# A change to a kernel

A Trainium2 kernel in raw Bass. Each change is traced through the code before it is run; then its result is given, and at the end why.

## The inputs

From the reference program:

~~~python
D_MODEL = 1024
BATCH = 1
SEQ = 256
DEPTH = 2
GRID_W = 64
CTX_LEN = 256
N_MIXERS = 2
MIXER_ATTN = 0
MIXER_POOL = 1
N_HEADS = 8
HEAD_DIM = 64
V_DIM = 2 * HEAD_DIM
QK_WIDTH = N_HEADS * 2 * HEAD_DIM
V_WIDTH = N_HEADS * V_DIM
ROPE_BASE = 10000.0
ROPE_PAIRS_PER_AXIS = HEAD_DIM // 4
POOL_WINDOWS = (2, 4, 8, 16)
N_POOL_GROUPS = len(POOL_WINDOWS)
POOL_GROUP = D_MODEL // N_POOL_GROUPS
D_FF = -(-8 * D_MODEL // (3 * 256)) * 256
Q_BLOCK = 128
ALPHA = (2.0 * DEPTH) ** 0.25
BETA = (8.0 * DEPTH) ** -0.25
LN_EPS = 1e-5
N_MOD = 6
N_ATTN_LAYERS = (DEPTH + 1) // 2
N_POOL_LAYERS = DEPTH // 2
DEPTH_2 = 1
NORM_EPS = 1e-6
REL_BUCKETS = 32
REL_MAX_DIST = 2048
A_HEADS = 8
A_IDX_HEADS = 4
A_IDX_DIM = 64
A_TOPK_MAX = 256
B_HEADS = 8
B_KV_HEADS = 2
B_GROUP = B_HEADS // B_KV_HEADS
B_CMP_LEN = 32
B_CMP_STRIDE = 16
B_SEL_LEN = 64
B_SEL_TOPK_MAX = 16
B_WINDOW = 512
B_Q_BLOCK = 64
C_GROUPS = ((128, 1), (512, 4), (2048, 16))
C_HEADS_PER_GROUP = 4
C_PAD = 2048
def setup_inputs(seed=0):
    out = dict(first_inputs(seed))
    for name, value in second_inputs(seed + 1).items():
        if name != "x":
            out[name + "_2"] = value
    return out
def setup_inputs(seed=0):
    import zlib
    import numpy as np
    out = dict(_drawn_inputs(seed))
    spreads = {}
    factors = {'b_mod': 4.26,
     'attn_lambda': 8.0,
     'attn_subln_g': 22.889,
     'pool_scale': 20.444,
     'qk_norm_g_2': 3.462}
    for name, (base, spread) in spreads.items():
        noise = np.random.default_rng([zlib.crc32(name.encode()), seed]).standard_normal(out[name].shape)
        drawn = base * np.exp(spread * noise) if base else spread * noise
        out[name] = jnp.asarray(drawn.astype(out[name].dtype))
    for name, factor in factors.items():
        out[name] = (out[name] * factor).astype(out[name].dtype)
    return out
~~~

## The kernel

This version passes the check below. Parts that the changes do not touch are left out, as marked.

~~~python
from contextlib import ExitStack
import numpy as np
import concourse.bass as bass
from concourse import mybir
F32 = mybir.dt.float32
F32R = mybir.dt.float32r
ALU = mybir.AluOpType
ACT = mybir.ActivationFunctionType
AX = mybir.AxisListType.X
P = 128
SEQ = 256
TT = SEQ // P
D = 1024
KC = D // P
NB = 512
PK = 4
HEADS = 8
HD = 64
# ... lines 19 to 32 left out
BQ, BKC, BVC, BKS, BVS, BKW, BVW, BG = 964, 1476, 1604, 1732, 1860, 1988, 2116, 2244
# ... lines 34 to 39 left out
N_CMP = (SEQ - CMP_LEN) // CMP_STRIDE + 1
# ... lines 41 to 48 left out
Z_SQUARES = [(0, 1, SS_AK), (256, 2, SS_KS), (128, 2, SS_KW), (0, 8, SS_BQ), (0, 8, SS_CQ), (0, 8, SS_CQ + 8),
# ... lines 50 to 54 left out
RING = 4
PARTS = 2
# ... lines 57 to 66 left out
def shape_constants():
    t = np.arange(SEQ)
    inv = np.power(np.float32(10000.0), -np.arange(16, dtype=np.float32) / np.float32(16))
    row = np.repeat(np.arange(SEQ // GRID_W, dtype=np.float32), GRID_W)
    col = np.tile(np.arange(GRID_W, dtype=np.float32), SEQ // GRID_W)
    ang = np.concatenate([row[:, None] * inv, col[:, None] * inv], axis=-1).astype(np.float32)
# ... lines 73 to 79 stand in the diff
    cmp_mask = np.where(cend[None, :] <= t[:, None], 0.0, NEG).reshape(TT, P, N_CMP)
    cmp_mask = cmp_mask.transpose(1, 0, 2).reshape(P, -1)
    table = np.concatenate([np.eye(P), rope_cos, causal, cmp_mask], axis=1).astype(np.float32)
    d = SEQ - 1 - np.arange(SROW)
    n = np.maximum(d, 0)
    exact = BUCKETS // 2
    nf = np.maximum(n, 1).astype(np.float32)
    large = exact + (np.log(nf / np.float32(exact)) / np.float32(np.log(MAX_DIST / exact))
                     * np.float32(BUCKETS - exact)).astype(np.int32)
    bucket = np.where(n < exact, n, np.minimum(large, BUCKETS - 1))
    onehot = ((bucket[None, :] == np.arange(BUCKETS)[:, None]) & (d >= 0)).astype(np.float32)
    rowmask = np.zeros((REL_HEADS, SROW), np.float32)
# ... lines 92 to 94 left out
    pool = np.zeros((len(POOL_WINDOWS), SEQ, SEQ), np.float32)
    for g, w in enumerate(POOL_WINDOWS):
        lo, hi = np.clip(t - w // 2, 0, SEQ), np.clip(t + w - w // 2, 0, SEQ)
        inside = (t[:, None] >= lo[None, :]) & (t[:, None] < hi[None, :])
        pool[g] = inside / (hi - lo)[None, :].astype(np.float32) - np.eye(SEQ)
# ... lines 100 to 106 stand in the diff
    out = []
    def add(key, w, kg, chunks, lo, hi, at=None):
        at = kg * PK if at is None else at
        src = w[at * P:(at + chunks) * P, lo:hi].rearrange("(c p) n -> p c n", p=P)
        out.append((key, [(src, 0, hi - lo)], chunks, hi - lo))
    def ffn(name, w_in, w_out):
# ... lines 113 to 118 left out
        for kg, (lo, hi) in enumerate(OUT_GROUPS):
            if hi - lo <= PK // 2:
                add((name + "_out", 0, kg), w_out, kg, hi - lo, 0, 2 * NB, lo)
            else:
                for nb in range(2):
                    add((name + "_out", nb, kg), w_out, kg, hi - lo, nb * NB, nb * NB + NB, lo)
    for nb, kg in QKV_ORDER:
        add(("qkv", nb, kg), a["attn_w_qkv"][0], kg, PK, nb * NB, nb * NB + NB)
    for kg in range(2):
        for nb in range(2):
            add(("wo", nb, kg), a["attn_w_o"][0], kg, PK, nb * NB, nb * NB + NB)
# ... lines 130 to 140 left out
    for kind, nb, br, kg in DENSE:
# ... lines 142 to 144 left out
        elif kind == "mix":
            lo = MIX + br * D + nb * NB
            add(key, w_in, kg, PK, lo, lo + NB)
        else:
            add(key, branch[br], 0, 2 if br == 2 else 4, nb * NB, nb * NB + NB)
    for kg in range(2):
        for nb in range(2):
            add(("w_out", nb, kg), a["w_out_2"][0], kg, PK, nb * NB, nb * NB + NB)
    ffn("ffn2", a["w_ffn_in_2"][0], a["w_ffn_out_2"][0])
    return out
def build(nc, a, out, scratch):
    panels = w_panels(a)
    panel_at = {key: i for i, (key, *_) in enumerate(panels)}
    with ExitStack() as ctx:
        def sb(name, cols, parts=P):
            return ctx.enter_context(nc.sbuf_tensor(name, [parts, cols], F32))
        def sem(name):
            return ctx.enter_context(nc.semaphore(name))
        def v3(ap, a_):
            return ap.rearrange("p (a b) -> p a b", a=a_)
        def parts(name, cols_, stack=ctx):
            return [stack.enter_context(nc.sbuf_tensor(f"{name}_{x}", [P, cols_], F32R)) for x in ("hi", "lo")]
        with ExitStack() as shared:
            ring_lo = [shared.enter_context(nc.sbuf_tensor(f"ring_lo{i}", [P, PK * NB], F32R)) for i in range(RING)]
        ring = [sb(f"ring{i}", PK * NB) for i in range(RING)]
        w_hi_buf = [ctx.enter_context(nc.sbuf_tensor(f"w_hi{i}", [P, PK * NB], F32R)) for i in range(PARTS)]
# ... lines 171 to 177 left out
        big = sb("big", 16384)
# ... lines 179 to 190 left out
        neghalf = sb("neghalf", 24)
# ... lines 192 to 196 left out
        modacc_raw = sb("modacc", MODS * NB)
        modacc = v3(modacc_raw[:], MODS)
        tmp = v3(sb("tmp", 2 * NB)[:], 2)
        small = sb("small", 368)
# ... lines 201 to 204 left out
        gates = small[:, 320:368].rearrange("p (t h g) -> p t h g", t=TT, h=8)
        srow = sb("srow", SROW, REL_HEADS)
        posT = sb("posT", 32)
        lam = sb("lam", 8)
# ... lines 209 to 215 stand in the diff
        whole = v3(big[:, 6144:10240], KC)
        lat_whole = v3(big[:, 6144:6144 + KC * SEQ], KC)
        shift_sums = v3(big[:, 11264:13312], KC)
        pool_m = v3(big[:, 13312:15360], TT * 4)
        pscale = big[:, 15360:16384]
        pooledT = v3(big[:, 2048:4096], KC)
        modring = [v3(aux[:, 4096 * i:4096 * i + 4096], KC) for i in range(MODS)]
        modhalf = [v3(aux[:, 4096 * i:4096 * i + 4096], KC // 2) for i in range(MODS)]
        g1row, g2row = aux[:, 8192:9216], aux[:, 9216:10240]
# ... lines 225 to 230 stand in the diff
        ft = v3(big[:, TT * ZW:TT * ZW + 28 * SEQ], 28)
        bias = v3(aux[:, 0:REL_HEADS * SEQ], REL_HEADS)
        masked_bias = [v3(aux[:, 8 * SEQ:8 * SEQ + 8 * P], 8), v3(aux[:, 12 * SEQ:20 * SEQ], 8)]
        kdup = aux[:, 7168:9728].rearrange("p (t b n) -> p t b n", t=TT, b=10)
        y_flat = y_tok.rearrange("p t n -> p (t n)")
        lbuf = [aux[:, 9216:9216 + SLOT], aux[:, 9216 + SLOT:9216 + 2 * SLOT], y_flat[:, 0:SLOT]]
        lbuf_a = [lbuf[0][:, 0:NB], lbuf[1][:, 0:NB], lbuf[0][:, NB:2 * NB]]
        gated_part = [lbuf[0][:, 2 * NB:3 * NB], lbuf[1][:, NB:2 * NB]]
        score = [tmp[:, 0, 0:128], tmp[:, 0, 128:384]]
        work = [tmp[:, 1, 0:128], tmp[:, 1, 128:384]]
        selmask = [aux[:, 7168:7296], aux[:, 7296:7552]]
        pT = [aux[:, 7680 + NB * i:7680 + NB * i + NB] for i in range(3)] + \
             [modacc_raw[:, NB:2 * NB], y_flat[:, SLOT:SLOT + NB]]
        z_sq = v3(aux[:, 11264:12288], TT)
        rel = v3(aux[:, 10240:10240 + 4 * SEQ], 4)
        v_spread = modacc_raw[:, 0:NB].rearrange("p (g h n) -> p g h n", g=2, h=4)
        cmp_probs = tmp[:, :, 384:512]
# ... lines 248 to 256 left out
        colsrc, possrc, oh_sb, rm_sb, rel_sb = (
            big[0:N_COLS, 0:P], big[0:32, 128:256], big[0:32, 256:640], big[0:REL_HEADS, 640:1024],
            big[0:32, 1024:1024 + REL_HEADS])
        lam_in = v3(big[:, 1100:1356], 4)
        lnsrc = big[0:8 * KC, 1356:1356 + P]
        banks_raw = ctx.enter_context(nc.psum_tensor("bank", [P, 8 * NB], F32))
        psum = [banks_raw[:, NB * i:NB * i + NB] for i in range(8)]
        filled = [sem(f"bank_filled{i}") for i in range(8)]
        emptied = [sem(f"bank_emptied{i}") for i in range(8)]
        w_landed = [sem(f"w_landed{i}") for i in range(RING)]
        w_used = sem("w_used")
        w_hi, w_lo, w_lo_mix, h_hi = sem("w_hi_by_act"), sem("w_lo_by_dve"), sem("mix_lo_by_pool"), sem("h_hi_done")
        odd_whole = sem("odd_chunks_whole")
        w_hi_first = sem("w_hi_first_by_dve")
        mod_landed = [sem(f"mod_landed{i}") for i in range(MODS)]
        mod_acc = sem("mod_acc")
# ... lines 273 to 278 stand in the diff
        rows_landed, poolm_landed, psc_landed = sem("rows_landed"), sem("pool_m_landed"), sem("pscale_landed")
        srow_done, srow_stored, bias_landed = sem("srow_done"), sem("srow_stored"), sem("bias_landed")
        consts_done, csil_done = sem("consts_done"), sem("csil_done")
        dve_step = sem("dve_step")
        rope_done, x_done, g1_used, g2_used, ln_used = (
            sem("rope_done"), sem("x_done"), sem("g1_used"), sem("g2_used"), sem("ln_rows_used"))
        var_done, rstd_done = sem("var_done"), sem("rstd_done")
        nmax_done, probs_done, o_done = sem("nmax_done"), sem("probs_done"), sem("o_done")
        sq_done, x_gained, mix_done = sem("sq_done"), sem("x_gained"), sem("mix_done")
        x_second = sem("x_second_tile")
        ssq_done, y_centred, xn_first = sem("x_squares_done"), sem("y_centred_by_act"), sem("xn_first_tile")
        mean_done = sem("first_tile_mean")
        xn_done, dup_done, k_normed = sem("xn_done"), sem("dup_done"), sem("k_normed")
        z_sq_used = sem("z_squares_used")
        xc_done, ckd_done = sem("xc_done"), sem("ckd_done")
        rel_used, l_done, exp2_done, p_done = (
            sem("rel_used"), sem("logits_done"), sem("exp2_done"), sem("p_done"))
        cmp_l_done, cmp_exp_done, cmp_p_done, spread_done, v_spread_done = (
            sem("cmp_logits_done"), sem("cmp_exp_done"), sem("cmp_p_done"), sem("spread_done"), sem("v_spread_done"))
        out_stored = sem("out_stored")
# ... lines 299 to 315 left out
        uses, where = [0] * 8, {}
        POOLS = {"gemm": (0, 1, 2, 3, 4, 5), "misc": (6, 7), "z": (0, 1, 2, 3), "side": (4, 5, 6, 7), "unit": (0, 1, 4, 5, 6), "mix": (2, 3), "O2": (7,),
# ... lines 318 to 320 left out
        def turned(stage, ch):
# ... lines 322 to 324 left out
        def result(eng, key):
            b, n = where[key]
            eng.wait_ge(filled[b], n)
            return psum[b]
        def empties(ins, key):
            ins.then_inc(emptied[where[key][0]], 1)
        def wait_emptied(eng, key):
            b, n = where[key]
            eng.wait_ge(emptied[b], n)
        def landings(i):
            return sum(len(panels[j][1]) for j in range(i % RING, i + 1, RING))
        lo_by_pool = [key[0] == "mix" for key, *_ in panels]
        split_panels = [i for i, (key, *_) in enumerate(panels) if key[0] not in WHOLE]
# ... lines 338 to 341 left out
        def raw_panel(i):
            _, _, chunks, width = panels[i]
            return ring[i % RING][:, 0:chunks * width].rearrange("p (c n) -> p c n", c=chunks)
        def panel_part(i, x):
            _, _, chunks, width = panels[i]
            buf = ring_lo[i % RING] if x else w_hi_buf[ordinal[i] % PARTS]
            return buf[:, 0:chunks * width].rearrange("p (c n) -> p c n", c=chunks)
# ... lines 349 to 381 left out
        def last_panel(stage, nb):
            return max(i for i, (key, *_) in enumerate(panels) if key[:2] == (stage, nb))
# ... lines 384 to 387 left out
        def mod_first_panel(eng, n):
# ... lines 389 to 391 left out
            eng.dma_start(modring[n % MODS], a["w_mod"][0, :, e * NB:(e + 1) * NB]
# ... lines 393 to 403 left out
            return comp in (2, 5, 8, 11)
        HALF_AT = {("ffn0", nb): m for nb, m in ((0, 8), (1, 9), (3, 10), (4, 11), (6, 12), (7, 13), (9, 14))}
        HALF_AT.update({("ffn1", 1): 18, ("ffn1", 2): 19})
        COMP_AT = {("ffn0", 0): 9, ("ffn0", 3): 5, ("ffn0", 6): 6, ("ffn0", 9): 7, ("ffn1", 4): 11}
        N_SMALL_LOADS = len(small_loads)
# ... lines 409 to 414 stand in the diff
        PAIRS = {"A": 4, "B": 4, "C": 2}
        UNITS2 = [(kind, qt, pr) for kind in "BCA" for qt in range(TT) for pr in range(PAIRS[kind])]
        SEGS = {"A": 1, "B": 2, "C": 3}
        O_BLOCK = {"A": 0, "B": 8, "C": 16}
        HIGHS_BEFORE = {"oT": 8, "ffn0_h": 12, "ffn1_h": 20, "z_h": 28, "mixed": 36, "ffn2_h": 44}
# ... lines 420 to 454 left out
        def prob_chunks(u):
            kind, qt, _ = UNITS2[u]
# ... lines 457 to 464 left out
        def out_high(group):
            kind, qt, _ = UNITS2[4 * group]
# ... lines 467 to 483 left out
        def _(pe):
            released = [0]
            next_panel = [0]
            def take(key, pool="gemm"):
                b = POOLS[pool][turn[pool] % len(POOLS[pool])]
                turn[pool] += 1
                if uses[b]:
                    pe.wait_ge(emptied[b], uses[b])
                uses[b] += 1
                where[key] = (b, uses[b])
                return psum[b]
            def fills(ins, key):
                ins.then_inc(filled[where[key][0]], 1)
# ... lines 497 to 507 left out
            def mm(o, l, r, start, stop, **kw):
                return nc.tensor.matmul(o, l, r, start=start, stop=stop, **kw)
            def product(o, ls, rs_, start, stop, **kw):
                pairs = [(0, 0)] if len(ls) == 1 else [(0, 0), (0, 1), (1, 0)]
                for n, (x, y) in enumerate(pairs):
                    ins = mm(o, ls[x], rs_[y], start and n == 0, stop and n == len(pairs) - 1, **kw)
# ... lines 514 to 525 left out
            def release(key, ins, filled_key=None):
# ... lines 527 to 530 left out
                else:
                    b, n = where[filled_key]
                    done[panel_at[key]] = (filled[b], n)
            def gemm(stage, lhs, tts, nb, width, groups, inputs=lambda c: (), pool="gemm"):
                banks = {tt: take((stage, nb, tt), pool) for tt in tts}
                last = groups[-1][1] - 1
                for kg, (lo, hi) in enumerate(groups):
                    w = panel((stage, nb, kg), nb > 0)
                    if nb == 0:
                        for c, wx, hx, first, final in sweeps(stage + "_h", (stage, nb, kg), range(lo, hi), inputs):
                            for tt in tts:
                                ins = mm(banks[tt][:, 0:width], lhs(tt, c)[hx], w[wx][:, c - lo, :],
                                         first and kg == 0, final and c == last)
                                if final and c == last:
                                    fills(ins, (stage, nb, tt))
                    else:
                        for tt in tts:
# ... lines 548 to 550 left out
                            if hi - 1 == last:
                                fills(ins, (stage, nb, tt))
# ... lines 553 to 596 left out
            def transposes(key, sources, pool="gemm"):
# ... lines 598 to 601 left out
                fills(ins, key)
            def mod_rows_first(n, pool):
                pe.wait_ge(mod_landed[n % MODS], 16 * (n // MODS + 1))
                bank = take(("modrow", n), pool)
                for j in range(KC):
                    q = 32 * (j % 4)
                    ins = mm(bank[q:q + 32, :], cs[:, 2 * j:2 * j + 32], modring[n % MODS][:, j, :], j < 4, j >= 4)
                fills(ins, ("modrow", n))
            def mod_columns_first(n, pool):
                wait_emptied(pe, ("modrow", n))
                bank = take(("modcol", n), pool)
                for s in range(4):
                    ins = mm(bank[:, 2 * s:2 * s + 2], modacc[:, n % MODS, s * P:(s + 1) * P], quarter2[:, :], True, True)
                fills(ins, ("modcol", n))
            def mod_sums(comp):
                pe.wait_ge(mod_acc, 2 * turn_of[comp] + 2)
                if mod_is_row(comp):
                    for half in range(2):
                        bank = take(("mod", comp, half), "misc")
                        fills(mm(bank[:, :], ones[:, :], modacc[:, half, :], True, True), ("mod", comp, half))
                else:
                    bank = take(("mod", comp, 0), "misc")
                    for j in range(KC):
                        ins = mm(bank[:, j:j + 1], modacc_raw[:, j * P:(j + 1) * P], ones[:, 0:1], True, True)
                    fills(ins, ("mod", comp, 0))
            def x_transposes_by_tile(stage, version, pools, idle):
                keep_busy(*idle)
                for tt in range(TT):
                    for ch in range(KC):
                        if ch % PK == 0:
                            pe.wait_ge(xn_done if tt else xn_first, 2 * version + 1 + ch // PK)
                        key = turned(stage, ch)
                        if tt == 0 and ch % 2 == 0:
                            take(key, pools[ch // PK])
                        part = turned_part(psum[where[key][0]], ch)
                        ins = nc.tensor.transpose(part[:, tt * P:(tt + 1) * P], y_tok[:, tt, ch * P:(ch + 1) * P], ident)
                        if tt == TT - 1 and ch % 2:
                            fills(ins, key)
            def token_tile(x, c, tt):
                return [x_[:, c, tt * P:(tt + 1) * P] for x_ in x]
            def ffn(name):
                for nb in range(FNB):
                    banks = [take((name, "g", nb)), take((name, "u", nb))]
                    for kg in range(2):
# ... lines 646 to 651 left out
                        if nb == 0:
                            for c, wx, hx, head, end in sweeps(name + "_h", (name + "_in", nb, kg),
                                                               range(kg * PK, kg * PK + PK),
                                                               lambda c: (turned(name + "_h", c),)):
                                for half in range(2):
                                    for s in range(2):
                                        lo = half * 256 + s * P
                                        ins = mm(banks[half][:, s * 256:s * 256 + 256], w[wx][:, c - kg * PK, lo:lo + P],
                                                 hT[hx][:, c, :], head and kg == 0 and s == 0, end and kg == 1,
                                                 skip_group_check=True)
                                    if end and kg == 1:
                                        fills(ins, (name, "gu"[half], nb))
                        else:
                            for half in range(2):
# ... lines 666 to 668 left out
                                if kg == 1:
                                    fills(ins, (name, "gu"[half], nb))
# ... lines 671 to 680 left out
            fills(mm(take("srow", "pre")[0:REL_HEADS, 0:SROW], rel_sb, oh_sb, True, True), "srow")
# ... lines 682 to 695 left out
            def keys(hg, kg, j):
# ... lines 697 to 699 left out
                if kg == 0:
                    take(("K", h), "dense")
                bank = psum[where[("K", h)][0]]
# ... lines 703 to 705 left out
                if kg == 1:
                    fills(ins, ("K", h))
                if j == 3:
                    release(key, ins, ("K", h) if kg == 1 else None)
            def queries(hg, kg, between=None):
                key = ("qkv", hg, kg)
                w = panel(key)
                for pr in range(2):
                    if kg == 0:
                        take(("Q", 2 * hg + pr), "out" if hg == 0 else "dense")
                    bank = psum[where[("Q", 2 * hg + pr)][0]]
# ... lines 717 to 722 left out
                    if kg == 1:
                        fills(ins, ("Q", 2 * hg + pr))
                    if pr == 0 and between is not None:
                        between()
                release(key, ins, ("Q", 2 * hg + 1) if kg == 1 else None)
            def vals(hg, kg, tt):
# ... lines 729 to 731 left out
                if kg == 0:
                    take(("V", hg, tt), "dense")
                bank = psum[where[("V", hg, tt)][0]]
                for c in range(PK):
                    ins = product(bank, token_tile(hcT, kg * PK + c, tt), [x[:, c, :] for x in held["v"]],
                                  kg == 0 and c == 0, kg == 1 and c == PK - 1)
                if kg == 1:
# ... lines 739 to 752 stand in the diff
                pe.wait_ge(rope_done, 4 * hg + 3 + j // 2)
                for m in range(2):
                    rows = slice(m * HD, (m + 1) * HD)
                    fills(mm(take(("S", u, m), "score"), qT[rows, h, qt * P:(qt + 1) * P], kT[rows, h, :],
                             True, True), ("S", u, m))
            def turn_probs(u):
                pe.wait_ge(probs_done, u + 1)
                transposes(("PT", u), [prob[u % 8][:, kb * P:(kb + 1) * P] for kb in range(4)], "misc")
            def values(u):
                hg, qt, j = UNITS0[u]
                h = 4 * hg + j
                if u % 4 == 0:
                    take(("O", u // 4), "out")
                o = psum[where[("O", u // 4)][0]]
                wait_emptied(pe, ("PT", u))
                for tt in range(4):
                    wait_emptied(pe, ("V", hg, tt))
                for kb in range(4):
                    ins = mm(o[:, j * P:(j + 1) * P], probs_turned(u)[:, kb * P:(kb + 1) * P],
                             v_tok[:, kb, h * P:(h + 1) * P], kb == 0, kb == 3)
                if u % 4 == 3:
                    fills(ins, ("O", u // 4))
            def late_columns():
                for n in (2, 3):
                    mod_columns_first(n, "misc")
            def early_keys():
                key = ("qkv", 2, 0)
                w = panel(key, False)
                for h in range(4):
                    take(("K", h), "dense")
                for x, y in ((0, 0), (1, 0), (0, 1)):
# ... lines 784 to 788 left out
                    for c in range(PK):
# ... lines 790 to 793 left out
                        for h in range(4):
                            ins = mm(psum[where[("K", h)][0]], w[x][:, c, h * P:(h + 1) * P], hcT[y][:, c, :],
                                     (x, y, c) == (0, 0, 0), False)
                release(key, ins)
            def late_keys():
                key = ("qkv", 2, 1)
                w = panel(key)
                for c in range(PK):
                    pe.wait_ge(late_tokens, c + 1)
                    for h in range(4):
                        ins = product(psum[where[("K", h)][0]], [x[:, c, h * P:(h + 1) * P] for x in w],
                                      [x[:, PK + c, :] for x in hcT], False, c == PK - 1)
                        if c == PK - 1:
                            fills(ins, ("K", h))
                release(key, ins, ("K", 3))
            def first_keys_and_queries():
                keep_busy("dense", 4)
                early_keys()
                for n in (2, 3):
                    mod_rows_first(n, "misc")
# ... lines 814 to 821 stand in the diff
                    if i == 1:
                        mod_sums(2)
                    if i % 2 == 1:
                        turn_probs(i - 1)
                        turn_probs(i)
                    elif i:
                        values(i - 2)
                        values(i - 1)
                    if i == 5:
                        mod_sums(3)
# ... lines 832 to 845 stand in the diff
                    scores(8 * hg + u + 1)
                    for i in (u + 2, u + 3):
                        vals(hg, i // 4, i % 4)
                if hg == 1:
                    o_transposes(0, "dense")
# ... lines 851 to 862 left out
            def wo_by_sweeps(kg, tts):
                key = ("wo", 0, kg)
                w = held["o", 0] = panel(key, False)
                for wx, hx in ((0, 0), (1, 0), (0, 1)):
                    if wx:
                        wait_lo(pe, panel_at[key])
                    for c in range(PK):
# ... lines 870 to 873 left out
                        for tt in tts:
                            if kg == 0 and (wx, hx, c) == (0, 0, 0):
                                take(("wo", 0, tt), "dense")
                            ins = mm(psum[where[("wo", 0, tt)][0]], token_tile(hT, kg * PK + c, tt)[hx], w[wx][:, c, :],
                                     kg == 0 and (wx, hx, c) == (0, 0, 0), kg == 1 and (wx, hx, c) == (0, 1, PK - 1))
                            if kg == 1 and (wx, hx, c) == (0, 1, PK - 1):
                                fills(ins, ("wo", 0, tt))
                if len(tts) == TT:
                    release(key, ins, ("wo", 0, TT - 1) if kg == 1 else None)
            def wo(nb, kg, tt):
                if tt == 0:
                    held["o", nb] = panel(("wo", nb, kg))
                if kg == 0:
                    take(("wo", nb, tt), "dense")
                bank = psum[where[("wo", nb, tt)][0]]
# ... lines 889 to 891 left out
                if kg == 1:
                    fills(ins, ("wo", nb, tt))
# ... lines 894 to 912 left out
            o_transposes(1, "misc")
# ... lines 914 to 917 left out
            x_transposes_by_tile("ffn0_h", 0, ("out", "misc"), ("misc", 10))
            ffn("ffn0")
            keep_busy("misc", 4)
            pe.wait_ge(poolm_landed, 16)
            for kt in range(TT):
                for ch in range(KC):
                    if ch % PK == 0:
                        pe.wait_ge(xn_done if kt else xn_first, 3 + ch // PK)
                    if kt == 0:
                        take(("pl", ch), "gemm" if ch < len(POOLS["gemm"]) else "misc")
                    bank = psum[where[("pl", ch)][0]]
                    ins = mm(bank[:, 0:SEQ], y_tok[:, kt, ch * P:(ch + 1) * P],
                             pool_m[:, kt * 4 + ch // 2, :], kt == 0, kt == TT - 1)
                    if kt == TT - 1:
                        fills(ins, ("pl", ch))
            w, = panel(("pool", 0, 0))
            for nb in range(2):
                for tt in range(TT):
                    for ch in range(PK * nb, PK * nb + PK):
                        wait_emptied(pe, ("pl", ch))
                    bank = take(("poolw", nb, tt))
                    for g in (2 * nb, 2 * nb + 1):
                        for c in range(2):
                            ins = mm(bank[:, (g % 2) * 256:(g % 2) * 256 + 256],
                                     pooledT[:, 2 * g + c, tt * P:(tt + 1) * P], w[:, 2 * g + c, :],
                                     c == 0, c == 1)
                    fills(ins, ("poolw", nb, tt))
            release(("pool", 0, 0), ins, ("poolw", 1, TT - 1))
            x_transposes_by_tile("ffn1_h", 2, ("gemm", "misc"), ("misc", 12))
            turn["gemm"] = 4
            ffn("ffn1")
            x_transposes_by_tile("z_h", 3, ("gemm", "misc"), ("misc", 10))
            dense_w = {}
            def dense_piece(piece, pool):
# ... lines 952 to 955 left out
                if kg == 0:
                    take(key + (tt,), pool)
                width = Z_BLOCKS[nb][1] - Z_BLOCKS[nb][0] if kind == "z" else NB
                bank = psum[where[key + (tt,)][0]][:, 0:width]
# ... lines 960 to 970 left out
                if last:
                    fills(ins, key + (tt,))
# ... lines 973 to 1047 left out
            def index_scores(qt):
# ... lines 1049 to 1051 left out
                for j in range(2):
                    rows = slice(j * HD, (j + 1) * HD)
                    bank = take(("I", qt, j), "z")
                    for pr in range(2):
                        ins = mm(bank[:, pr * 256:pr * 256 + nk], ft[rows, 5 + pr, qt * P:(qt + 1) * P],
                                 ft[rows, 7, 0:nk], True, True)
                    fills(ins, ("I", qt, j))
# ... lines 1059 to 1061 left out
            def compress():
                w, = panel(("cmp", 0, 0))
                pe.wait_ge(xc_done, 1)
                bank = take("cmp", "z")
                for i in range(4):
                    kv = i // 2
                    for l in range(16):
                        ins = mm(bank[0:N_CMP, i * HD:(i + 1) * HD], xc[:, i, l, :], w[:, kv * 16 + l, :],
                                 l == 0, l == 15)
                fills(ins, "cmp")
# ... lines 1072 to 1095 left out
            held = tuple(where[turned("z_h", ch)][0] for ch in range(0, KC, 2))
            POOLS["z"] = tuple(b for b in range(8) if b not in held) + held
            for nb, (lo, hi) in enumerate(Z_BLOCKS[:Z_BESIDE]):
                gemm("z", lambda tt, c: token_tile(hT, c, tt), range(TT), nb, hi - lo, HALVES,
                     inputs=lambda c: (turned("z_h", c),), pool="z")
# ... lines 1101 to 1139 left out
            def mixed_transposes(half):
                pe.wait_ge(mix_done, half + 1)
                for ch in range(PK * half, PK * half + PK, 2):
                    transposes(turned("mixed", ch), [y_tok[:, tt, c * P:(c + 1) * P] for c in (ch, ch + 1)
# ... lines 1144 to 1147 left out
            gemm_by_tile("w_out", lambda tt, c: token_tile(hT, c, tt), HALVES, lambda c: (turned("mixed", c),), pool="mixA",
# ... lines 1149 to 1154 left out
        def _(act):
# ... lines 1156 to 1168 left out
            def highs(stage, dst, func, kw=lambda ch: {}, chunks=range(KC)):
                for lo in range(chunks[0], chunks[-1] + 1, PK):
                    for ch in range(lo, lo + PK):
                        part = turned_part(result(act, turned(stage, ch)), ch)
                        nc.scalar.activation(dst[:, ch, :], part, func, **kw(ch)).then_inc(h_hi, 1)
                    if func == ACT.Identity:
                        for ch in range(lo + 1, lo + PK, 2):
                            part = turned_part(psum[where[turned(stage, ch)][0]], ch)
# ... lines 1177 to 1179 left out
            def row_load(dst, src, sem_):
                act.dma_start(dst, src.partition_broadcast(P)).then_inc(sem_, 16)
            def bias_row(dst, l, comp, sem_):
                row_load(dst, a["b_mod"][l, comp * D:(comp + 1) * D], sem_)
# ... lines 1184 to 1186 left out
                    row_load(ln_rows[:, i, :], a[w][n // 2, n % 2, :], ln_landed)
            act.dma_start(cs_in[:, 0, :], a["c"].rearrange("a (p j) -> p (a j)", p=P)).then_inc(c_landed, 16)
            act.dma_start(cs_in[:, 1, :], a["c_ctx"].rearrange("(p j) -> p j", p=P)).then_inc(c_landed, 16)
            act.dma_start(table[:, :], a["const_table"]).then_inc(table_landed, 16)
# ... lines 1191 to 1197 stand in the diff
            nc.scalar.activation(lam[:, 2:4], lam[:, 0:2], ACT.Exp).then_inc(lam_exp, 1)
            centred = [0]
            def normalise_first(n):
                centred[0] += 1
# ... lines 1202 to 1206 left out
                for half in range(2):
                    y = y_tok[:, 0, half * NB:half * NB + NB]
# ... lines 1209 to 1234 left out
            def key_copy(h):
                empties(nc.scalar.activation(kT[:, h, :], result(act, ("K", h))[:, :], ACT.Copy), ("K", h))
            def query_copy(pr):
                empties(nc.scalar.activation(qT[:, 2 * pr:2 * pr + 2, :], v3(result(act, ("Q", pr))[:, :], 2), ACT.Copy,
                                             scale=-HD ** -0.5), ("Q", pr))
            def value_copy(hg, tt):
                empties(nc.scalar.activation(v_tok[:, tt, hg * NB:hg * NB + NB], result(act, ("V", hg, tt))[:, :],
                                             ACT.Copy), ("V", hg, tt))
            def exps(u):
                act.wait_ge(nmax_done, u + 1)
                if u >= 8:
                    b, n = where[("PT", u - 8)]
                    act.wait_ge(filled[b], n)
# ... lines 1248 to 1251 left out
                for m, dst in enumerate((prob[u % 8], tmp[:, u % 2, :])):
                    o = NMIN + 2 * (u % 4) + m
                    s = (SUM0, SUM1)[m] + u
                    empties(nc.scalar.activation(dst, result(act, ("S", u, m))[:, :], ACT.Exp,
                                                 bias=small[:, o:o + 1], scale=-1.0, accum_out=small[:, s:s + 1]),
                            ("S", u, m))
            def probs_copy(u):
                empties(nc.scalar.activation(probs_turned(u), result(act, ("PT", u))[:, :], ACT.Copy), ("PT", u))
            def squares(g):
                bank = result(act, ("O", g))
                act.wait_ge(probs_done, 8 * (g // 2) + 8)
                nc.scalar.activation(tmp[:, g % 2, :], bank[:, :], ACT.Square).then_inc(sq_done, 1)
# ... lines 1264 to 1328 left out
            row_load(big[:, 11264:13312], a["const_pool_sums"], rows_landed)
# ... lines 1330 to 1371 left out
            def features(*firsts):
                for b0 in firsts:
                    n = 1 if b0 in (4, 7) else 2
                    src = v3(result(act, ("ft", b0))[:, 0:n * SEQ], n)
# ... lines 1376 to 1389 left out
            def z_tile(nb, tt):
# ... lines 1391 to 1393 left out
                if nb < len(Z_SQUARES):
                    at, heads, _ = Z_SQUARES[nb]
# ... lines 1396 to 1435 left out
            def pair_out(u):
                key, at = out_group(u)
                if at == 3:
                    src = result(act, key)[:, :]
                    dst = out_high(u // 4)
                    src = src.rearrange("p (t n q) -> p t n q", t=TT, n=2) if UNITS2[u][0] == "C" else v3(src, 4)
                    nc.scalar.activation(dst, src, ACT.Copy, scale=0.5).then_inc(pair_hi, 1)
# ... lines 1443 to 1505 left out
        def _(dve):
            steps = [0]
            V = nc.vector
            def step(ins):
                ins.then_inc(dve_step, 1)
                steps[0] += 1
            def settle():
                dve.wait_ge(dve_step, steps[0])
# ... lines 1514 to 1523 left out
            def lows(stage, dst, shift=None, scale=None, chunks=range(KC)):
                assert highs[0] == HIGHS_BEFORE[stage] + chunks[0]
                for ch in chunks:
# ... lines 1527 to 1536 left out
                    hi = dst[0][:, ch, :].bitcast(F32)
                    if shift is not None:
                        ins = V.tensor_tensor(dst[1][:, ch, :], full, hi, ALU.subtract)
                    elif scale is not None:
                        ins = V.scalar_tensor_tensor(dst[1][:, ch, :], part, scale(ch), hi, ALU.mult, ALU.subtract)
                    else:
                        ins = V.tensor_tensor(dst[1][:, ch, :], part, hi, ALU.subtract)
# ... lines 1544 to 1551 left out
            step(V.memset(neghalf[:, :], -0.5))
# ... lines 1553 to 1586 left out
            def mod_first(n):
                comp, half = divmod(FIRST[n], 2)
                src = result(dve, ("modcol", n))[:, 0:8].rearrange("p (s c) -> p c s", c=2)
                bcol = cols[:, COL_BMOD + comp * KC + half * 4:COL_BMOD + comp * KC + half * 4 + 4]
                step(V.scalar_tensor_tensor(modcol[:, comp, half * 4:half * 4 + 4], src[:, 0, :], float(comp),
                                            bcol, ALU.add, ALU.add))
                empties(V.scalar_tensor_tensor(modcol[:, 2 + comp, half * 4:half * 4 + 4], src[:, 1, :],
# ... lines 1594 to 1630 left out
            def mod_finish(comp):
                if mod_is_row(comp):
                    for half in range(2):
                        cols_ = slice(half * NB, half * NB + NB)
                        bank = result(dve, ("mod", comp, half))
                        dst = (g1row if comp % 6 == 2 else g2row)[:, cols_]
                        dve.wait_ge(g_landed[comp % 6], 16 * (comp // 6 + 1))
                        empties(V.tensor_tensor(dst, bank[:, :], dst, ALU.add), ("mod", comp, half))
# ... lines 1639 to 1661 left out
            for ch in range(PK, KC):
                full = whole[:, ch, :]
                highs[0] += 1
                dve.wait_ge(h_hi, highs[0])
                for lo, slot in ((0, 2), (SEQ, 0)):
                    step(V.tensor_scalar(full[:, lo:lo + SEQ], full[:, lo:lo + SEQ], mod_col(slot + 1)(ch),
                                         mod_col(slot)(ch), ALU.mult, ALU.add))
                settle()
# ... lines 1670 to 1690 stand in the diff
                b = where[("S", u, 0)][0]
                o = NMIN + 2 * (u % 4)
                V.tensor_reduce(small[:, o:o + 2], v3(banks_raw[:, NB * b:NB * b + 2 * NB], 2), AX, ALU.min)\
                    .then_inc(nmax_done, 1)
            def combine(u):
# ... lines 1696 to 1703 left out
                V.scalar_tensor_tensor(p0, tmp[:, u % 2, :], f, p0, ALU.mult, ALU.add).then_inc(probs_done, 1)
            rstds, xns = [0], [0]
            def inverse_root():
                rstds[0] += 1
                dve.wait_ge(rstd_done, rstds[0])
            def head_var(g):
# ... lines 1710 to 1713 left out
                step(V.tensor_reduce(ssq, v3(tmp[:, g % 2, :], 4), AX, ALU.add))
# ... lines 1715 to 1717 left out
            def head_norm(g):
                inverse_root()
# ... lines 1720 to 1749 left out
            turn_pair("K", 0)
            turn_pair("K", 1)
            turn_pair("Q", 0)
            turn_pair("Q", 1)
# ... lines 1754 to 1766 left out
            turn_pair("K", 2)
            turn_pair("K", 3)
# ... lines 1769 to 1772 left out
            turn_pair("Q", 2)
            turn_pair("Q", 3)
# ... lines 1775 to 1784 left out
            def residual_piece(stage, gate, nb, tt):
                sl = slice(nb * NB, nb * NB + NB)
# ... lines 1787 to 1804 left out
            def residual_stats(stage, gate, used, last):
# ... lines 1806 to 1816 left out
                inverse_root()
                inverse_root()
# ... lines 1819 to 1824 left out
            def normalise_second():
                for half in range(2):
                    y = y_tok[:, 1, half * NB:half * NB + NB]
# ... lines 1828 to 1957 left out
            def head_sums(nb):
                _, heads, idx = Z_SQUARES[nb]
# ... lines 1960 to 2024 left out
            def compressed_keys():
                bank = result(dve, "kcT")
                src = bank[:, 0:2 * P].rearrange("p (g n) -> p g n", g=2)[:, :, 0:N_CMP]
# ... lines 2028 to 2035 left out
            def compressed_scores():
                for half in range(2):
                    src = result(dve, ("cmpS", half))[:, 0:P].rearrange("p (t h n) -> p t h n", t=TT, h=4)
# ... lines 2039 to 2069 left out
            def top_keys(i):
                qt, it = divmod(i, TOPK // 8)
                src = score[qt] if it == 0 else work[qt]
# ... lines 2073 to 2085 left out
            for tt in range(TT):
                src = z[:, tt, BKC:BKC + 4 * HD].rearrange("p (b n) -> p b n", b=4)
# ... lines 2088 to 2194 left out
            def pair_low(u):
                key, at = out_group(u)
                if at == 3:
# ... lines 2198 to 2200 left out
                    if UNITS2[u][0] == "C":
                        src = bank[:, :].rearrange("p (t n q) -> p t n q", t=TT, n=2)
# ... lines 2203 to 2212 left out
            def gated(piece):
# ... lines 2214 to 2220 left out
                gate, y, part = z[:, tt, at:at + NB], y_tok[:, tt, nb * NB:nb * NB + NB], gated_part[tt]
# ... lines 2222 to 2257 left out
            for u in range(len(UNITS2)):
# ... lines 2259 to 2267 left out
                if u == 1:
                    inverse_root()
# ... lines 2270 to 2283 left out
            def residual(stage, nb, tt):
                x = x_tok[:, tt, nb * NB:nb * NB + NB]
# ... lines 2286 to 2307 left out
        def _(pool):
# ... lines 2309 to 2320 left out
            def inverse_root(src, dst, exponent):
                roots[0] += 1
                pool.wait_ge(var_done, roots[0])
                nc.gpsimd.tensor_tensor(dst, src, exponent, ALU.pow).then_inc(rstd_done, 1)
            def head_roots(part):
# ... lines 2326 to 2328 left out
                for tt in range(TT):
                    for at in range(lo, hi, 7):
                        end = min(at + 7, hi)
                        ins = nc.gpsimd.tensor_tensor(rs[:, tt, at:end], ss[:, tt, at:end], neghalf[:, 0:end - at],
                                                      ALU.pow)
                ins.then_inc(rstd_done, 1)
            def token_root(tt):
                inverse_root(small[:, 24 + tt:25 + tt], small[:, 32 + tt:33 + tt], neghalf[:, 0:1])
            def token_roots(dst=small[:, 32:34]):
                inverse_root(small[:, 24:26], dst, neghalf[:, 0:2])
            def first_tile_affine():
                x = x_tok[:, 0, :]
                pool.wait_ge(x_second, 1)
# ... lines 2342 to 2350 stand in the diff
                if stage == "ffn0_out":
                    first_tile_affine()
            token_roots(rms_z)
            head_roots(0)
            token_roots()
# ... lines 2356 to 2361 left out
        def _(sp):
            def row_load(dst, src, sem_):
                sp.dma_start(dst, src.partition_broadcast(P)).then_inc(sem_, 16)
# ... lines 2365 to 2370 left out
            for i, (key, srcs, chunks, width) in enumerate(panels):
# ... lines 2372 to 2379 left out
                for src, lo, n in srcs:
                    sp.dma_start(slot[:, :, lo:lo + n], src).then_inc(w_landed[i % RING], 16)
# ... lines 2382 to 2388 left out
            for nb in range(2):
                for tt in range(TT):
                    wait_emptied(sp, ("ffn2_out", nb, tt))
                    half = slice(nb * NB, nb * NB + NB)
# ... lines 2393 to 2398 left out
def kernel(**inputs):
# ... lines 2400 to 2402 left out
    arrays = {f"in_{n}": np.ascontiguousarray(inputs[n]) for n in _INS}
# ... lines 2404 to 2410 left out
~~~

## The check

Each version is built for the chip and then run in the instruction-level simulator with its race detector on. The run must end, and the outputs must be finite and agree with the reference within bounds. A version can fail by a data race, a semaphore race, a deadlock, NaN or inf, wrong values, a read of memory that it has not written, or a refusal by the build. The simulator fills memory that was never written with NaN and refuses most reads of bytes that still belong to an earlier tile.

## Change 1, to the kernel above

~~~diff
--- before.py
+++ after.py
@@ -73,7 +73,6 @@
     cos, sin = np.cos(ang), np.sin(ang)
     rope_cos = np.concatenate([cos, cos, cos, cos], 1).T
     rope_sin = np.concatenate([-sin, sin, -sin, sin], 1).T
-    swap = np.eye(P)[np.arange(P) ^ 32]
     dist = P + np.arange(P)[:, None] - np.arange(SEQ)[None, :]
     causal = np.where(dist >= 0, 0.0, NEG)
     cend = np.arange(N_CMP) * CMP_STRIDE + CMP_LEN - 1
@@ -100,7 +99,7 @@
     sums = pool.astype(np.float64).sum(1).astype(np.float32)
     sums = np.repeat(sums, KC // len(POOL_WINDOWS), axis=0).reshape(-1)
     pool = pool.reshape(len(POOL_WINDOWS), TT, P, SEQ).transpose(2, 1, 0, 3)
-    turned = np.ascontiguousarray(np.concatenate([swap, rope_sin], axis=1).astype(np.float32))
+    turned = np.ascontiguousarray(rope_sin.astype(np.float32))
     return {"const_table": table, "const_turn": turned, "const_onehot": onehot, "const_rowmask": rowmask,
             "const_pool": np.ascontiguousarray(pool.reshape(P, -1)).astype(np.float32), "const_pool_sums": sums}
 def w_panels(a):
@@ -209,7 +208,7 @@
         qT = v3(big[:, 0:2048], HEADS)
         kT = v3(big[:, 2048:6144], HEADS)
         v_tok = v3(big[:, 6144:10240], 4)
-        swap, rope_sin = big[:, 11776:11904], big[:, 11904:12160]
+        rope_sin = big[:, 11776:12032]
         hT = [v3(p_[:], KC) for p_ in h_parts]
         hcT = [v3(p_[:], KC) for p_ in (hc_hi, hc_lo)]
         ffT = [v3(p_[:], FC) for p_ in ff_parts]
@@ -225,6 +224,7 @@
         ln_rows = v3(aux[:, 10240:12288], 2)
         prob = [aux[:, 9216 + NB * i:9216 + NB * i + NB] for i in range(6)] + \
                [big[:, 10240 + NB * i:10240 + NB * i + NB] for i in range(2)]
+        swapped_rows = [big[:, 10240 + NB * i:10240 + NB * i + NB] for i in range(3)]
         aT = v3(y_tok[:, 1, :], 2)
         o_rows = [y_tok[:, 0, 0:NB], y_tok[:, 0, NB:2 * NB], big[:, 11264:11264 + NB], aT[:, 0, :]]
         z = v3(big[:, 0:TT * ZW], TT)
@@ -273,6 +273,7 @@
         x_landed, ctx_landed, c_landed = sem("x_landed"), sem("ctx_landed"), sem("c_landed")
         table_landed, cols_landed, lam_landed = sem("table_landed"), sem("cols_landed"), sem("lam_landed")
         turn_landed, late_tokens = sem("rope_turn_landed"), sem("late_tokens_low")
+        swap_landed = [sem(f"swapped_rows_landed{i}") for i in range(3)]
         ln_landed, g_landed = sem("ln_landed"), {2: sem("g1_bias_landed"), 5: sem("g2_bias_landed")}
         lam_sum, lam_exp, gates_done = sem("lam_sum"), sem("lam_exp"), sem("gates_done")
         pair_hi = sem("pair_out_hi")
@@ -409,6 +410,12 @@
         ROOTS_BEFORE_TILES, ROOTS_BEFORE_Z = 4, 13
         neg_mean = small[:, 28:29]
         UNITS0 = [(hg, qt, j) for hg in range(2) for qt in range(TT) for j in range(4)]
+        def features_of(kind, pr):
+            return kT[:, 2 * pr:2 * pr + 2, SEQ:] if kind == "K" else qT[:, 2 * pr:2 * pr + 2, :]
+        def swap_home(kind, pr):
+            return pr % 2 if kind == "K" else 2 - 2 * (pr % 2)
+        def swapped_of(kind, pr):
+            return v3(swapped_rows[swap_home(kind, pr)], 2)
         def probs_turned(u):
             return aT[:, u % 2, :] if u < 10 else prob[(u - 2) % 8]
         NMIN, SUM0, SUM1, MIXED, HEAD = 176, 128, 144, 160, 184
@@ -739,14 +746,6 @@
                     fills(ins, ("V", hg, tt))
                 if tt == 3:
                     release(key, ins, ("V", hg, tt) if kg == 1 else None)
-            def swap_keys(pr):
-                for h in (2 * pr, 2 * pr + 1):
-                    wait_emptied(pe, ("K", h))
-                pe.wait_ge(turn_landed, 16)
-                fills(mm(v3(take(("swapK", pr), "misc"), 2), swap, kT[:, 2 * pr:2 * pr + 2, SEQ:], True, True), ("swapK", pr))
-            def swap_queries(pr):
-                wait_emptied(pe, ("Q", pr))
-                fills(mm(v3(take(("swapQ", pr), "misc"), 2), swap, qT[:, 2 * pr:2 * pr + 2, :], True, True), ("swapQ", pr))
             def scores(u):
                 hg, qt, j = UNITS0[u]
                 h = 4 * hg + j
@@ -814,8 +813,6 @@
                 queries(0, 0, late_columns)
                 late_keys()
                 queries(0, 1)
-                swap_keys(0)
-                swap_keys(1)
             def second_keys_and_queries():
                 for i in range(8):
                     keys(1, i // 4, i % 4)
@@ -832,14 +829,10 @@
                 queries(1, 0)
                 values(6)
                 values(7)
-                swap_keys(2)
-                swap_keys(3)
                 queries(1, 1)
                 mod_sums(4)
             def values_and_scores(hg):
                 vals(hg, 0, 0)
-                swap_queries(2 * hg)
-                swap_queries(2 * hg + 1)
                 vals(hg, 0, 1)
                 for u in (0, 2, 4):
                     scores(8 * hg + u)
@@ -1191,7 +1184,7 @@
             for dst, src in small_loads:
                 act.dma_start(dst, src).then_inc(cols_landed, 16)
             act.dma_start(lam_in, a["attn_lambda"][0].partition_broadcast(P)).then_inc(lam_landed, 16)
-            act.dma_start(big[:, 11776:12160], a["const_turn"]).then_inc(turn_landed, 16)
+            act.dma_start(rope_sin, a["const_turn"]).then_inc(turn_landed, 16)
             act.wait_ge(c_landed, 32)
             nc.scalar.activation(cs[:, 0:16].rearrange("p (j c) -> p c j", c=2), cs_in, ACT.Silu).then_inc(csil_done, 1)
             act.wait_ge(lam_sum, 1)
@@ -1670,21 +1663,22 @@
                 V.tensor_tensor(hcT[1][:, ch, :], full, hcT[0][:, ch, :].bitcast(F32), ALU.subtract)\
                     .then_inc(late_tokens, 1)
             def turn_pair(kind, pr):
-                buf = (kT[:, 2 * pr:2 * pr + 2, SEQ:] if kind == "K" else qT[:, 2 * pr:2 * pr + 2, :])
-                t = v3(tmp[:, 0, :], 2)
+                buf = features_of(kind, pr)
+                turned_rows = swapped_of(kind, pr)
                 if pr == 0 and kind == "K":
                     dve.wait_ge(turn_landed, 16)
                 sin2 = rope_sin.unsqueeze(1).broadcast_to([P, 2, SEQ])
                 cos2 = rope_cos.unsqueeze(1).broadcast_to([P, 2, SEQ])
-                settle()
-                empties(V.tensor_tensor(t, v3(result(dve, ("swap" + kind, pr))[:, :], 2), sin2, ALU.mult), ("swap" + kind, pr))
+                ropes[0] += 1
+                swap_uses[swap_home(kind, pr)] += 1
+                dve.wait_ge(swap_landed[swap_home(kind, pr)], 64 * swap_uses[swap_home(kind, pr)])
+                settle()
+                step(V.tensor_tensor(turned_rows, turned_rows, sin2, ALU.mult))
                 step(V.tensor_tensor(buf, buf, cos2, ALU.mult))
-                wait_emptied(dve, ("swap" + kind, pr))
-                settle()
-                V.tensor_tensor(buf, buf, t, ALU.add).then_inc(rope_done, 1)
-                ropes[0] += 1
+                settle()
+                V.tensor_tensor(buf, buf, turned_rows, ALU.add).then_inc(rope_done, 1)
                 dve.wait_ge(rope_done, ropes[0])
-            ropes = [0]
+            ropes, swap_uses = [0], [0, 0, 0]
             def maxima(u):
                 result(dve, ("S", u, 0))
                 result(dve, ("S", u, 1))
@@ -2342,9 +2336,31 @@
                 nc.gpsimd.tensor_tensor(x, y_tok[:, 0, :], ln_rows[:, 0, :], ALU.mult).then_inc(x_gained, 1)
                 pool.wait_ge(x_gained, 1)
                 nc.gpsimd.tensor_tensor(x, x, ln_rows[:, 1, :], ALU.add).then_inc(ln_used, 1)
+            def swap_rows(kind, pr):
+                if kind == "K":
+                    if pr == 2:
+                        for u in (6, 7):
+                            b, n = where[("PT", u)]
+                            pool.wait_ge(filled[b], n)
+                    for h in (2 * pr, 2 * pr + 1):
+                        wait_emptied(pool, ("K", h))
+                else:
+                    if pr % 2:
+                        pool.wait_ge(rope_done, 2 * pr - 1)
+                    wait_emptied(pool, ("Q", pr))
+                src, dst = features_of(kind, pr), swapped_of(kind, pr)
+                for q in range(0, P, 32):
+                    pool.dma_start(dst[q:q + 32], src[q ^ 32:(q ^ 32) + 32]).then_inc(swap_landed[swap_home(kind, pr)], 16)
             pool.wait_ge(consts_done, 1)
-            for _ in range(4):
+            for hg in range(2):
+                swap_rows("K", 2 * hg)
+                swap_rows("K", 2 * hg + 1)
+                if hg:
+                    inverse_root(small[:, 40:44], small[:, 32:36], neghalf[:, 0:4])
+                swap_rows("Q", 2 * hg)
+                swap_rows("Q", 2 * hg + 1)
                 inverse_root(small[:, 40:44], small[:, 32:36], neghalf[:, 0:4])
+            inverse_root(small[:, 40:44], small[:, 32:36], neghalf[:, 0:4])
             for stage in ("wo", "ffn0_out", "poolw", "ffn1_out"):
                 for tt in range(TT):
                     token_root(tt)
~~~

### Trace

1. The diff, hunk by hunk.
- Constants: the `swap` matrix goes, and `const_turn` shrinks to `rope_sin` [128, 256].
- Views: `rope_sin` becomes `big[:, 11776:12032]`. `swapped_rows` adds three 512-column slots at big 10240, 10752 and 11264.
- Semaphores: `swap_landed[0..2]` are new.
- Helpers: `features_of`, `swap_home` and `swapped_of`.
- PE: `swap_keys`, `swap_queries` and their eight calls go, along with eight takes of "misc" banks.
- Act: the load now targets `rope_sin`.
- DVE: `turn_pair` waits on `swap_landed` and multiplies in place in the slot instead of in `tmp[:, 0, :]`.
- Pool: `swap_rows` issues four DMAs per pair, interleaved with the four `inverse_root` calls.

2. Does the DMA compute what the matmul did? The old `swap` was `np.eye(P)[np.arange(P) ^ 32]`, a symmetric permutation, so output partition p held row p ^ 32. The new loop has q = 0, 32, 64, 96 and copies `src[q ^ 32:(q ^ 32) + 32]` to `dst[q:q + 32]`: 32–63 to 0–31, 0–31 to 32–63, 96–127 to 64–95, 64–95 to 96–127. That is the same map.

3. Shapes. kT is [128, 8, 512], so `kT[:, 2*pr:2*pr+2, SEQ:]` is [128, 2, 256]. qT gives [128, 2, 256] too, and a slot through `v3(..., 2)` matches. Each DMA is [32, 2, 256] fp32 on both sides, with partitions in dim 0 and a contiguous last dim. No PSUM is involved and no dtype changes, so a GpSimd-issued DMA is legal. `rope_cos` and `rope_sin` are still [128, 256], broadcast to [128, 2, 256].

4. Slots. `swap_home` gives K0→0, K1→1, Q0→2, Q1→0, K2→0, K3→1, Q2→2, Q3→0. Pool issues K0, K1, Q0, Q1, root, K2, K3, root, Q2, Q3, root, root. DVE turns K0, K1, Q0, Q1, K2, K3, Q2, Q3, so `rope_done` reaches 1 to 8 in that order.

5. Is each source complete before its DMA reads it? For K, Pool waits `wait_emptied(pool, ("K", h))` for both heads; that increment sits on `key_copy`, the activation that writes kT. For Q it waits on `("Q", pr)`, incremented by `query_copy`. An engine-attached increment marks completion, so the copied values are in place.

6. Could DVE overwrite the source while a DMA still reads it? `step(V.tensor_tensor(buf, buf, cos2, ALU.mult))` follows `dve.wait_ge(swap_landed[...], 64 * swap_uses[...])`. Four DMAs add 16 each. The Trainium skill's DMA page warns that several DMAs in flight together on one semaphore make intermediate values ambiguous; a wait for their full sum is sound. Here 64 is the full sum of the four, provided the next batch on that semaphore has not started. That is step 7.

7. Slot 0: Q1's DMAs wait for `rope_done` ≥ 2*1−1 = 1, which K0's final add raises. DVE had passed its wait at 64 by then, and the slot is read out. K2's wait on PT 6 filled implies scores(6), which waited for `4*0 + 3 + 2//2` = 4, so Q1 is done. Q3 waits for 2*3−1 = 5, K2's add. Counts on `swap_landed[0]` are 64, 128, 192, 256, each batch issued after the prior wait passed. Slot 1: K3 follows the same PT waits, `rope_done` ≥ 4 covering K1 at 2. Slot 2: Q2 comes later on Pool than those waits, covering Q0 at 3. No semaphore race shows.

8. Overlay with `prob[6]` (big 10240) and `prob[7]` (10752). Unit 6's `exps` writes slot 0 after its S banks fill, and PE had waited for `rope_done` 4 first; Q1 has finished with the slot. Unit 7 writes slot 1 under the same bound, after K1. K2 and K3 overwrite only after `filled` for PT 6 and PT 7, set by the last transpose reading each prob. `combine` changes those bytes before `probs_done`, which precedes the transposes.

9. The second half: unit 14 has hg 1, j = 2, so scores wait for 4 + 3 + 1 = 8, after Q3's add. Its `exps` then writes slot 0 safely. Unit 15 also waits for 8, past K3's 6. `probs_turned` for u ≥ 10 uses prob[0..5] in aux, outside the slots.

10. Slot 2 overlays `o_rows[2]`, big 11264:11776. If index 2 serves group 2, its O bank needs scores of units 8 to 11, which wait for at least 7; Q2's add is the seventh. The later `const_pool_sums` load at 11264 has its waits left out, but it already overlapped `rope_sin`, last read at rope 8. Earlier uses of big 10240:11776 are only partly printed; the shown `whole` ends at 10240.

11. DVE body. The first multiply writes the slot, the second writes `buf`; both go through `step`, and `settle()` waits for both before the add. The add carries `rope_done`, and `dve.wait_ge(rope_done, ropes[0])` closes the pair. `ropes` and `swap_uses` are defined before the first call. `turn_landed` is still awaited at K0 before `rope_sin` is read.

12. Removed PE waits. PE no longer waits for K and Q to empty, or for `turn_landed`. Scores wait on `rope_done`, whose chain runs through `swap_landed` back to Pool's emptied waits, so kT and qT stay ordered. `keys` and `queries` reuse banks through `take`.

13. Bank numbering. "misc" is (6, 7). The takes vanish as 2, 2, 2, 2 in adjacent pairs, apart from intervening calls between two swap_queries: there are none, so turn parity after each site is unchanged. `uses` counts are produced by `take`, so filled and emptied counts follow.

14. Could Pool deadlock? Before root 1 it needs K0, K1, Q0, Q1, and Q1's wait is on K0's turn, issued earlier. Root 1 needs `var_done` 1. `squares(0)` waits for `probs_done` 8, units 0 to 7, which need only rope 4. K2 then needs PT 6 and 7, taken at i = 7 of the PE loop. Root 2 sits between K3 and Q2; group 1 ends with `values(7)`, before `queries(1, 1)`, so its statistics need no Q2. Roots 3 and 4 follow Q3. The number of roots is 1 + 2 + 1 = 4 as before. The exact DVE places of `head_var` for roots 1 and 2 lie in lines left out at 1754 to 1772; gaps there, after the Q1 turn and after the K3 turn, fit one root each.

15. Q3's wait for rope 5 is met by K2's turn, whose DMA was issued before root 2. Pool never waits on a turn whose DMA it has yet to issue, in the printed lines.

16. Weighing. No certain fault emerges. The riskiest access is the K2 DMA into `prob[6]`, closed by `pool.wait_ge(filled[b], n)` for u = 6 and 7, with scores' `rope_done` wait closing the reverse direction. What remains is the unprinted place of `head_var` against Pool's root order and earlier use of big above 10240. The forecast is a pass.

Verdict before the run: it passes the check (chance of passing: 83 in 100).

### Result

The version passed the check.

## Why change 1 passed

A near version failed with a semaphore race:

~~~text
SemaphoreRace: DVE (I-9192) waits for semaphore $138 swapped_rows_landed >= 64, which can be met by Pool (I-11291) (incremented it to 16), Pool (I-11292) (incremented it to 32), Pool (I-11293) (incremented it to 48), Pool (I-11294) (incremented it to 64) and also by Pool (I-11302) (incremented it to 144), Pool (I-11303) (incremented it to 160), Pool (I-11304) (incremented it to 176), Pool (I-11305) (incremented it to 192): on hardware the wait may pass after either.
~~~

From that version to this one:

~~~diff
--- before.py
+++ after.py
@@ -274,5 +274,5 @@
         table_landed, cols_landed, lam_landed = sem("table_landed"), sem("cols_landed"), sem("lam_landed")
         turn_landed, late_tokens = sem("rope_turn_landed"), sem("late_tokens_low")
-        swap_landed = sem("swapped_rows_landed")
+        swap_landed = [sem(f"swapped_rows_landed{i}") for i in range(3)]
         ln_landed, g_landed = sem("ln_landed"), {2: sem("g1_bias_landed"), 5: sem("g2_bias_landed")}
         lam_sum, lam_exp, gates_done = sem("lam_sum"), sem("lam_exp"), sem("gates_done")
@@ -413,6 +413,8 @@
         def features_of(kind, pr):
             return kT[:, 2 * pr:2 * pr + 2, SEQ:] if kind == "K" else qT[:, 2 * pr:2 * pr + 2, :]
+        def swap_home(kind, pr):
+            return pr % 2 if kind == "K" else 2 - 2 * (pr % 2)
         def swapped_of(kind, pr):
-            return v3(swapped_rows[pr % 2 if kind == "K" else 2 - 2 * (pr % 2)], 2)
+            return v3(swapped_rows[swap_home(kind, pr)], 2)
         def probs_turned(u):
             return aT[:, u % 2, :] if u < 10 else prob[(u - 2) % 8]
@@ -1669,5 +1671,6 @@
                 cos2 = rope_cos.unsqueeze(1).broadcast_to([P, 2, SEQ])
                 ropes[0] += 1
-                dve.wait_ge(swap_landed, 64 * ropes[0])
+                swap_uses[swap_home(kind, pr)] += 1
+                dve.wait_ge(swap_landed[swap_home(kind, pr)], 64 * swap_uses[swap_home(kind, pr)])
                 settle()
                 step(V.tensor_tensor(turned_rows, turned_rows, sin2, ALU.mult))
@@ -1676,5 +1679,5 @@
                 V.tensor_tensor(buf, buf, turned_rows, ALU.add).then_inc(rope_done, 1)
                 dve.wait_ge(rope_done, ropes[0])
-            ropes = [0]
+            ropes, swap_uses = [0], [0, 0, 0]
             def maxima(u):
                 result(dve, ("S", u, 0))
@@ -2348,5 +2351,5 @@
                 src, dst = features_of(kind, pr), swapped_of(kind, pr)
                 for q in range(0, P, 32):
-                    pool.dma_start(dst[q:q + 32], src[q ^ 32:(q ^ 32) + 32]).then_inc(swap_landed, 16)
+                    pool.dma_start(dst[q:q + 32], src[q ^ 32:(q ^ 32) + 32]).then_inc(swap_landed[swap_home(kind, pr)], 16)
             pool.wait_ge(consts_done, 1)
             for hg in range(2):
~~~

The easiest break was the DVE wait on swapped rows. Pool issues K0, K1 and Q0 with no wait on any turn, so their DMAs can be in flight together. The near version counted all of them on one `swap_landed`. Its first wait, `>= 64`, was meant for four K0 DMAs (16 to 64). The message says I-11302 to I-11305, raising it from 128 to 192, can also meet it. Their values, 144 to 192, are those of the third batch, by count Q0. The wait could then pass with K0 rows missing.

The rule, from the message and the Trainium skill's DMA page: a completion count identifies a batch only if each uncounted increment of the same semaphore is ordered after the wait or after the increments that the wait counts.

Here `swap_landed[swap_home(kind, pr)]` puts K0, K1 and Q0 on three semaphores. Reuse is ordered: Q1 waits `pool.wait_ge(rope_done, 2 * pr - 1)`, that is 1, reached by K0's final add. K2 waits until PT 6 and 7 are filled, whose scores needed `rope_done` 4. K3 and Q2 follow those waits on Pool; Q3 waits for 5. So each batch starts after DVE passed the previous wait on its semaphore, and after the slot's readers finished.

The trace in hindsight. The forecast was right. Step 7 decided it, by showing per slot that the next batch cannot start before the previous wait passed; steps 8 and 9 closed the overlay with `prob[6]` and `prob[7]`. Recounted: 1, 4 and 5 for Q1, K2 and Q3, 8 for units 14 and 15, and four roots all agree. Step 14 rested on left-out lines for where `head_var` sits among the turns, and step 10 for the waits before the `const_pool_sums` load, for earlier use of `big` above 10240, and for the group that uses `o_rows[2]`. The pass settles these doubts for the simulator only.

To carry over. When a change moves on-chip work to batches of DMAs counted on a semaphore, check for each wait that every later batch on that same semaphore is ordered after the wait or after the increments that it counts; give batches that may overlap separate semaphores.
